# A change to a kernel

A Trainium2 kernel in raw Bass. Each change is traced through the code before it is run; then its result is given, and at the end why.

## The inputs

From the reference program:

~~~python
D_MODEL = 1024
BATCH = 1
SEQ = 256
DEPTH = 1
MEM_LEN = 256
HEAD_DIM = 64
MIX_WIDTH = D_MODEL
DA_WIDTH = MIX_WIDTH // 2
SB_WIDTH = MIX_WIDTH - DA_WIDTH
DA_HEADS = DA_WIDTH // (2 * HEAD_DIM)
DA_V = 2 * HEAD_DIM
SB_HEADS = SB_WIDTH // HEAD_DIM
DA_Q_COLS = DA_HEADS * 2 * HEAD_DIM
DA_K_COLS = DA_HEADS * 2 * HEAD_DIM
DA_V_COLS = DA_HEADS * DA_V
SB_COLS = SB_HEADS * HEAD_DIM
IN_COLS = DA_Q_COLS + DA_K_COLS + DA_V_COLS + 3 * SB_COLS
ROT_DIM = HEAD_DIM // 4
ROPE_THETA = 500000.0
X_HEADS = 4
X_HEAD_DIM = D_MODEL // X_HEADS
D_FF = 4 * D_MODEL
Q_BLOCK = 128
EPS = 1e-6
ROPE_THETA_2 = 10000.0
NORM_EPS = 1e-6
NEG = -1e30
NSA_HEADS = 12
NSA_KV_GROUPS = 3
NSA_HPG = NSA_HEADS // NSA_KV_GROUPS
CMP_BLOCK = 32
CMP_STRIDE = 16
CMP_HIDDEN = 256
SLC_BLOCK = 64
SLC_TOPK = 16
WIN_SIZE = 512
SLC_Q_BLOCK = 64
WIN_Q_BLOCK = 128
DIL_PAIRS = ((128, 1), (512, 4), (2048, 16))
DIL_GROUPS = len(DIL_PAIRS)
DIL_HPG = 4
DIL_HEADS = DIL_GROUPS * DIL_HPG
def setup_inputs(seed=0):
    out = dict(first_inputs(seed))
    for name, value in second_inputs(seed + 1).items():
        if name != "x":
            out[name + "_2"] = value
    return out
def setup_inputs(seed=0):
    import zlib
    import numpy as np
    out = dict(_drawn_inputs(seed))
    spreads = {}
    factors = {'lambda_k1': 3.127,
     'lambda_q2': 3.306,
     'g_subln': 4.834,
     'g_cross': 8.0,
     'g_mem': 8.0,
     'g_mlp': 3.211,
     'norm1_g_2': 7.557,
     'q_norm_a_2': 8.0,
     'k_norm_cmp_2': 8.0,
     'k_norm_slc_2': 8.0,
     'k_norm_win_2': 8.0,
     'cmp_k_pos_2': 5.913,
     'q_norm_b_2': 8.0,
     'k_norm_b_2': 8.0,
     'norm2_g_2': 8.825,
     'cmp_v_pos_2': 6.064}
    for name, (base, spread) in spreads.items():
        noise = np.random.default_rng([zlib.crc32(name.encode()), seed]).standard_normal(out[name].shape)
        drawn = base * np.exp(spread * noise) if base else spread * noise
        out[name] = __import__('jax').numpy.asarray(drawn.astype(out[name].dtype))
    for name, factor in factors.items():
        out[name] = (out[name] * factor).astype(out[name].dtype)
    return out
~~~

## The kernel

This version passes the check below. Parts that the changes do not touch are left out, as marked.

~~~python
import math
from contextlib import ExitStack
import numpy as np
import concourse.bass as bass
from concourse import mybir
D = 1024
S = 256
P = 128
NT = S // P
KT = D // P
HD = 64
EPS = 1e-6
# ... lines 13 to 20 left out
C_ID, C_TRI, C_ONE = 0, 128, 256
# ... lines 22 to 28 left out
def constants():
# ... lines 30 to 49 left out
    for g, (win, dil) in enumerate(DIL):
# ... lines 51 to 56 left out
def build(nc, a, out):
# ... lines 58 to 60 left out
    with ctx:
# ... lines 62 to 67 left out
        LO = [sb(f"w_lo{i}", [P, 4096], f32r) for i in range(2)]
        XH = [sb(f"x_hi{i}", [P, 2048], f32r) for i in range(2)]
        XL = [sb(f"x_lo{i}", [P, 2048], f32r) for i in range(2)]
        xn = sb("xn", [P, NT, D])
        h = sb("h", [P, NT, D])
        gbuf = [sb(f"gain{i}", [P, D]) for i in range(2)]
        cst = sb("cst", [P, C_SMALL])
        mbf = sb("mbf", [P, P + C_ALL - C_SMALL], bf16)
        AR = sb("arena", [P, 16712])
        ST = sb("small", [P, 1710])
        posi = sb("posi", [P, NT], i32)
        PS = ctx.enter_context(nc.psum_tensor("ps", [P, 4096], f32))
        st_at = [0]
        def small(n):
            st_at[0] += n
            assert st_at[0] <= 1710, st_at[0]
            return ST[:, st_at[0] - n:st_at[0]]
        def bank(b, n=1):
            return PS[:, 512 * b:512 * (b + n)]
        ident = cst[:, C_ID:C_ID + P]
        tri = cst[:, C_TRI:C_TRI + P]
        negones = cst[:, C_ONE:C_ONE + P]
        identb = mbf[:, 0:P]
        def maskb(col, n):
            return mbf[:, P + col - C_SMALL:P + col - C_SMALL + n]
        u_qa, u_ka, u_va, u_vs = (AR[:, 1024 * i:1024 * i + 1024].rearrange("p (t c) -> p t c", t=NT)
                                  for i in range(4))
        qaT, kaT, qsT, ksT = (AR[:, 4096 + 1024 * i:5120 + 1024 * i] for i in range(4))
        kmT = AR[:, 8192:10240]
        vm = AR[:, 10240:12288].rearrange("p (t c) -> p t c", t=NT)
        memx = vm
        pr1 = [AR[:, 12288 + 512 * i:12800 + 512 * i] for i in range(4)]
        sbz = [AR[:, 0:768], AR[:, 14336:15104]]
        sba = [AR[:, 768:1536], AR[:, 15104:15872]]
        comb1 = AR[:, 15872:16384]
        sq1 = AR[:, 12288:13312]
        qxT = AR[:, 0:2048]
        u2 = AR[:, 0:2 * GM].rearrange("p (t c) -> p t c", t=NT)
        qT = AR[:, 8520:10056]
        kT = AR[:, 10056:11592]
        qbT = AR[:, 11592:13128]
        kbT = AR[:, 13128:14664]
        kdup = [AR[:, 11592:12360], AR[:, 12360:13128]]
# ... lines 111 to 116 stand in the diff
        ta = AR[:, 14664:16200]
        act_q = AR[:, 14664:15688]
        comb2 = gbuf[1][:, 0:256]
        g45 = AR[:, 8520:9544]
        sq_junk = AR[:, 14664:15688]
        sqb = xn[:, :, :].rearrange("p t c -> p (t c)")[:, 0:1536]
        eps = small(1)
        marks = small(40)
        ss_n, y0_n, nr_n = small(14), small(14), small(14)
        t_nr1, t_nr2 = small(48), small(48)
        rstd_n = small(14)
        r45 = small(2)
        rB, diag = AR[:, 15688:15944], AR[:, 15944:16200]
        den, nmx = small(160), small(160)
        coef = small(4)
        lamv = AR[:, 14848:15104]
        lamp = AR[:, 15104:15232]
        lams = small(2)
        lame = small(2)
        nlam = small(1)
        gsub = small(128)
        ss_s, y0_s, rs_s = small(8), small(8), small(8)
        posf = small(2)
        ang = small(32)
        rn = small(32)
        scs = small(32)
        rp = AR[:, 14336:14848]
        gq = small(6 * 64)
        T1, T2 = gbuf[1][:, 256:384], gbuf[1][:, 384:512]
        ss_h, y0_h, rs_h = small(24), small(24), small(24)
        pe2 = small(32)
        vecs = small(128)
        w2sb = sb("w2sb", [P, 2, 2, 64])
        sgn = small(72)
        smax = small(24)
        cden = small(24)
        dl = [small(24) for _ in range(4)]
        d8 = [small(8) for _ in range(3)]
        cwork = gbuf[0][:, :]
# ... lines 156 to 163 stand in the diff
        x_loaded, mem_loaded, cst_loaded = sem("x_loaded"), sem("mem_loaded"), sem("cst_loaded")
        msk_loaded, misc_loaded = sem("msk_loaded"), sem("misc_loaded")
        gain_loaded = [sem(f"gain_loaded{i}") for i in range(7)]
        out_stored = sem("out_stored")
        hi_done = sem("hi_done")
        lo_done = sem("lo_done")
        lo_first = sem("lo_first")
        w1_loaded = sem("w1_loaded")
        raw_used = sem("raw_used")
        strip_done = sem("strip_done")
        evac_done = sem("evac_done")
        tb_done = sem("tb_done")
        tb_hi = sem("tb_hi")
        tb_evac = sem("tb_evac")
        xn_ready = sem("xn_ready")
        norm_sq = sem("norm_sq")
        norm_used = sem("norm_used")
        src_ready = sem("src_ready")
        masks_ready = sem("masks_ready")
        rope_arg = sem("rope_arg")
        rope_sin = sem("rope_sin")
        lam_arg, lam_exp = sem("lam_arg"), sem("lam_exp")
        qk_ready = sem("qk_ready")
        sc_done = sem("sc_done")
        mx_done = sem("mx_done")
        ex_done = sem("ex_done")
        tr_done = sem("tr_done")
        pt_done = sem("pt_done")
        pv_done = sem("pv_done")
        post_done = sem("post_done")
        sub_sq, sub_y0 = sem("sub_sq"), sem("sub_y0")
        z_done, z_ln = sem("z_done"), sem("z_ln")
        z_sp, z_cum, z_at, z_pv = sem("z_sp"), sem("z_cum"), sem("z_at"), sem("z_pv")
        up_evac = sem("up_evac")
        sq_ready = sem("sq_ready")
        a_hi, a_lo = sem("a_hi"), sem("a_lo")
        hn_sq, hn_ss, hn_y0, hn_done = sem("hn_sq"), sem("hn_ss"), sem("hn_y0"), sem("hn_done")
        at_ready, ge_arg, ge_exp, hid_ready = (sem("at_ready"), sem("ge_arg"), sem("ge_exp"),
                                               sem("hid_ready"))
        kc_ss, kc_y0, kc_ready = sem("kc_ss"), sem("kc_y0"), sem("kc_ready")
        sg_arg, sg_exp = sem("sg_arg"), sem("sg_exp")
        cs_arg, cs_exp, pc_ready = sem("cs_arg"), sem("cs_exp"), sem("pc_ready")
# ... lines 206 to 213 left out
        dve_step = sem("dve_step")
# ... lines 215 to 239 left out
        for c, mode in enumerate(("tok", "tok", "tok", "T", "T", "tok")):
            col_strip(a["w_in"], 512 * c, 512, mode, 0)
        for c in range(4):
            col_strip(a["w_xkv"], 512 * c, 512, "T" if c < 2 else "tok", 1)
        for c in range(2):
            row_strip([(a["w_out"], 512 * c), (a["w_out"], 512 * c + 256)], 0, 4 * c, c == 0, c == 1)
        for c in range(2):
            col_strip(a["w_xq"], 512 * c, 512, "T", 1)
# ... lines 248 to 251 left out
        IN2 = len(strips)
# ... lines 253 to 270 left out
        W1_PARTS = [(kT.rearrange("p (k n) -> p k n", n=256), "cmp_k_w1_2", 8, 6),
# ... lines 272 to 274 left out
                    (AR[:, 16200:16712].rearrange("p (k n) -> p k n", n=256), "cmp_v_w1_2", 12, 2),
                    (xn[:, 1, 512:1024].rearrange("p (k n) -> p k n", n=256), "cmp_v_w1_2", 14, 2)]
        half_of = {}
        for n, (_, _, s) in enumerate(halves):
# ... lines 279 to 282 left out
        for s, d in enumerate(strips):
            if d["mode"] in ("tok", "T"):
                d["pair"] = 2 * (turn % 2) if not 6 <= s <= 9 else 2 * (s == 7)
                turn += 1
                banks = [d["pair"], d["pair"] + 1]
# ... lines 288 to 292 left out
            if d["mode"] in ("tok", "T") or d["last"]:
# ... lines 294 to 297 left out
        BANKED = [s for s, d in enumerate(strips) if d.get("last")]
        GAIN_OF = {11: 2, 15: 3, IN2 + 16: 6}
        def yb_bank(b):
            return 4 + (TB_Y2 + 4 + b) % 4
# ... lines 302 to 307 left out
        for t, hs in [(0, (0, 1)), (0, (2, 3)), (1, (0,)), (1, (1,)), (1, (2,)), (1, (3,))]:
            w = P * (t + 1)
            segs = []
            for hh in hs:
                for c in range(2):
                    r = slice(64 * c, 64 * c + 64)
                    segs.append(dict(
                        row=64 * c, qk=[(qaT[r, 256 * hh + P * t:256 * hh + P * t + P], kaT[r, 256 * hh:256 * hh + w])],
                        mask=[(w - P, maskb(C_CAUS, P))],
                        v=[u_va[:, k, P * hh:P * hh + P] for k in range(t + 1)], vw=P))
            units.append(dict(kind="diff", t=t, hs=hs, w=w, segs=segs, pr=pr1))
        U_X = len(units)
        for t in range(NT):
            for pair in range(2):
                segs = []
                for hh in (2 * pair, 2 * pair + 1):
                    segs.append(dict(
                        row=0, qk=[(qxT[:, 256 * k + P * t:256 * k + P * t + P], kmT[:, 256 * k:256 * k + 256])
                            for k in (2 * hh, 2 * hh + 1)],
                        mask=[], v=[vm[:, k, 256 * hh:256 * hh + 256] for k in range(NT)], vw=256))
                units.append(dict(kind="cross", t=t, hs=(2 * pair, 2 * pair + 1), w=256, segs=segs, pr=pr1))
        U_A = len(units)
        for t in range(NT):
            w = P * (t + 1)
            n = 4 if t == 0 else 2
            for u in range(12 // n):
                hs = tuple(range(n * u, n * u + n))
                segs = []
                for hh in hs:
                    r = slice(64 * (hh % 2), 64 * (hh % 2) + 64)
                    g = hh // 4
                    segs.append(dict(
                        row=r.start, qk=[(qbT[r, 256 * (hh // 2) + P * t:256 * (hh // 2) + P * t + P],
                             kbT[r, 256 * (hh // 2):256 * (hh // 2) + w])],
                        mask=[(0, maskb(C_DIL + 384 * g + P * t, w))],
                        v=[u2[:, k, VB + 64 * hh:VB + 64 * hh + 64] for k in range(t + 1)], vw=64))
                units.append(dict(kind="dil", t=t, hs=hs, w=w, segs=segs, pr=pr2))
        U_N = len(units)
        for t in range(NT):
            w = P * (t + 1)
            for u in range(6 if t == 0 else 12):
                hs = (2 * u, 2 * u + 1) if t == 0 else (u,)
                segs = []
                for hh in hs:
                    r = slice(64 * (hh % 2), 64 * (hh % 2) + 64)
                    g = hh // 4
                    for b, vcol in ((0, VS), (1, VW)):
                        kc = 768 * b + 256 * g
                        segs.append(dict(
                            row=r.start, qk=[(qT[r, 256 * (hh // 2) + P * t:256 * (hh // 2) + P * t + P], kT[r, kc:kc + w])],
# ... lines 358 to 360 left out
        NU = len(units)
# ... lines 362 to 379 left out
        def _(sp):
# ... lines 381 to 384 left out
            for n, name in enumerate(("lambda_q1", "lambda_q2", "lambda_k1", "lambda_k2")):
                misc.append((lamv[:, 64 * n:64 * n + 64], a[name][0].partition_broadcast(P)))
            misc.append((gsub, a["g_subln"][0].partition_broadcast(P)))
            for n, name in enumerate(("q_norm_a_2", "k_norm_slc_2", "k_norm_win_2", "q_norm_b_2",
                                      "k_norm_b_2", "k_norm_cmp_2")):
                misc.append((gq[:, 64 * n:64 * n + 64], a[name][0].partition_broadcast(P)))
            for n, name in enumerate(("cmp_k_pos_2", "cmp_v_pos_2")):
                misc.append((vecs[16 * n:16 * n + 16, :], a[name][0].rearrange("(t q) d -> t (q d)", q=2)))
            for n, name in enumerate(("cmp_k_w2_2", "cmp_v_w2_2")):
# ... lines 394 to 396 left out
            for n, (src, size, s) in enumerate(halves):
                if n in W1_AT:
                    sp.wait_ge(norm_used, 4)
                    sp.wait_ge(tb_done, 32)
                    for dst, kv, k0, nk in W1_PARTS[2 * W1_AT.index(n):2 * W1_AT.index(n) + 2]:
                        src1 = a[kv][0].rearrange("(k p) n -> p k n", p=P)[:, k0:k0 + nk, :]
# ... lines 403 to 409 left out
                if n >= 3:
# ... lines 411 to 416 left out
                    elif n - 3 == RAW_W1:
                        sp.wait_ge(raw_used, 1)
# ... lines 419 to 425 left out
                if n == 4:
                    sp.dma_start(AR[:, 0:C_ALL - C_SMALL], a["cst"][:, C_SMALL:C_ALL]).then_inc(msk_loaded, 16)
# ... lines 428 to 430 left out
            for b in range(4):
                t, c = b // 2, slice(512 * (b % 2), 512 * (b % 2) + 512)
# ... lines 433 to 436 left out
        def _(pool):
            for s in range(NS):
# ... lines 439 to 451 left out
                for q, n in enumerate(half_of[s]):
# ... lines 453 to 455 left out
                    for i, (c0, c1) in enumerate(parts):
# ... lines 457 to 463 left out
        def _(act):
            chain = [0]
            def link(ins):
                chain[0] += 1
                ins.then_inc(act_step, 1)
                act.wait_ge(act_step, chain[0])
            def norm_stats(i, src):
                if i == 1:
                    act.wait_ge(norm_used, i)
                junk = AR[:, 4096:5120] if i == 0 else sq_junk
# ... lines 474 to 476 left out
                c = slice(2 * i, 2 * i + 2)
# ... lines 478 to 480 left out
            def hi(s, part=None):
# ... lines 482 to 485 left out
                for q, n in enumerate(half_of[s]):
# ... lines 487 to 492 left out
            tb = [0]
            fill = [0]
            def fill_hi():
                buf, done = FILLS[fill[0]]
                act.wait_ge(strip_done, done)
                for b in range(4):
                    t, kh = b // 2, b % 2
                    act.wait_ge(tb_done, tb[0] + 1)
                    dst = XH[buf][:, 1024 * kh:1024 * kh + 1024].rearrange("p (k u) -> p k u", u=S)
                    src = bank(4 + tb[0] % 4).rearrange("p (k u) -> p k u", u=P)
                    nc.scalar.activation(dst[:, :, P * t:P * t + P], src, ACT.Copy).then_inc(tb_hi, 1)
                    tb[0] += 1
                fill[0] += 1
            def exps(n):
# ... lines 507 to 512 left out
                for i in range(last + 1):
                    c = slice(u["w"] * i, u["w"] * i + u["w"])
# ... lines 515 to 528 left out
            act.wait_ge(tb_done, 4)
# ... lines 530 to 537 left out
            tb[0] += 4
# ... lines 539 to 545 left out
            for half in range(2):
                if half == 0:
                    hi(9, 0)
                js = (2 * half, 2 * half + 1)
# ... lines 550 to 558 left out
                if half == 0:
# ... lines 560 to 563 left out
                for j in (2 * half, 2 * half + 1):
# ... lines 565 to 568 left out
                hi(10 + half)
# ... lines 570 to 585 left out
            def mlp(base, a0, abuf, before):
                for i in range(2, 16):
                    hi(base + i)
                    for j in range(8):
                        if up_strip(0, j) == i - 2:
                            act.wait_ge(sq_ready, a0 + j + 1)
                            act.wait_ge(strip_done, down_strip(base, j - 2) + 1 if j >= 2 else before)
                            c = slice(1024 * (j % 2), 1024 * (j % 2) + 1024)
# ... lines 594 to 639 left out
            for n in range(U_A, NU):
# ... lines 641 to 651 left out
            tb[0] = TB_Y2
# ... lines 653 to 667 left out
        def _(dve):
# ... lines 669 to 672 left out
            def link(ins):
                chain[0] += 1
                ins.then_inc(dve_step, 1)
                dve.wait_ge(dve_step, chain[0])
# ... lines 677 to 692 left out
            tb = [0]
            fill = [0]
# ... lines 695 to 706 left out
            def fill_lo():
                buf, done = FILLS[fill[0]]
                dve.wait_ge(strip_done, done)
                for b in range(4):
                    t, kh = b // 2, b % 2
                    dve.wait_ge(tb_hi, 4 * fill[0] + b + 1)
                    c = slice(1024 * kh, 1024 * kh + 1024)
                    dst = XL[buf][:, c].rearrange("p (k u) -> p k u", u=S)[:, :, P * t:P * t + P]
                    sub = XH[buf][:, c].bitcast(f32).rearrange("p (k u) -> p k u", u=S)[:, :, P * t:P * t + P]
                    src = bank(4 + tb[0] % 4).rearrange("p (k u) -> p k u", u=P)
                    V.tensor_tensor(dst, src, sub, ALU.subtract).then_inc(tb_evac, 1)
                    tb[0] += 1
                fill[0] += 1
            def tb_take(fn, last=None):
                dve.wait_ge(tb_done, tb[0] + 1)
                fn(bank(4 + tb[0] % 4)).then_inc(tb_evac, 1)
                tb[0] += 1
                dve.wait_ge(tb_evac, tb[0])
            def evac(s, dst, scale=None, rows=None, rb=False):
                d = strips[s]
                dve.wait_ge(strip_done, s + 1)
                src = bank(d["pair"], 2)
# ... lines 729 to 746 left out
            def residual(s, gain):
                r = BANKED.index(s)
                for b in range(4):
                    t, c = b // 2, slice(512 * (b % 2), 512 * (b % 2) + 512)
# ... lines 751 to 765 left out
            def broadcast_rstd(i, dst):
                for t in range(NT):
                    x = V.tensor_scalar(diag[:, P * t:P * t + P], ident, rstd_n[:, 2 * i + t:2 * i + t + 1], None,
# ... lines 769 to 778 left out
            for b in range(4):
                t, c = b // 2, slice(512 * (b % 2), 512 * (b % 2) + 512)
# ... lines 781 to 788 left out
            V.tensor_copy(mbf[:, P:], AR[:, 0:C_ALL - C_SMALL]).then_inc(masks_ready, 1)
            V.tensor_copy(identb, ident).then_inc(masks_ready, 1)
# ... lines 791 to 835 left out
            for x, dst, scale in ((0, qaT, 0.125), (1, kaT, 1.0)):
                for b in range(2):
                    tb_take(lambda src: V.tensor_scalar(dst[:, 512 * b:512 * b + 512], src, scale, None, ALU.mult))
# ... lines 839 to 875 left out
            dve.wait_ge(tb_done, 8)
# ... lines 877 to 891 left out
            for half in range(2):
                for j in (2 * half, 2 * half + 1):
# ... lines 894 to 896 left out
                if half == 0:
                    sub_norm()
                evac(8 + half, vm[:, :, 512 * half:512 * half + 512])
# ... lines 900 to 925 left out
            def activate(j, done, a0, abuf, i=None):
# ... lines 927 to 937 left out
                c = slice(1024 * (j % 2), 1024 * (j % 2) + 1024)
# ... lines 939 to 986 left out
                link(V.tensor_tensor(va, va, vb, ALU.add))
                dve.wait_ge(hn_y0, i + 1)
                newton(rs_h[:, 0:2 * heads], ss_h[:, 0:2 * heads], y0_h[:, 0:2 * heads], HD)
                r = bc(rs_h[:, 0:2 * heads].rearrange("p (t m) -> p t m", t=NT).unsqueeze(3), [P, NT, heads, HD])
                for o in outs:
                    link(V.tensor_tensor(o, va, r, ALU.mult))
                signal(hn_done, 1)
            def u2_evac(c):
                evac(IN2 + c, u2[:, :, 512 * c:512 * c + strips[IN2 + c]["w"]], rows=r45)
            def dup_views(buf):
                v = buf.rearrange("p (t g d c) -> p t g d c", t=NT, g=3, d=2)
                return [v[:, :, :, 0, :], v[:, :, :, 1, :]]
            u2_evac(0)
            u2_evac(1)
            x = u2[:, :, QA:QA + 768].rearrange("p t (m c) -> p t m c", c=HD)
            head_norm(0, QA, 12, 0, [x])
            u2_evac(2)
            for kv, col in ((0, KC), (1, VC)):
                for o in dup_views(cdup[:, 768 * kv:768 * kv + 768]):
                    link(V.tensor_copy(o, u2[:, :, col:col + 192].rearrange("p t (g c) -> p t g c", g=3)))
            signal(at_ready, 1)
            u2_evac(3)
            gv = sgn.rearrange("p (t c) -> p t c", t=NT)
            V.tensor_scalar(gv, u2[:, :, GA:GA + 36], -80.0, None, ALU.max).then_inc(sg_arg, 1)
            tb_take(lambda src: V.tensor_copy(pe2, src[:, 0:32]))
            for b in range(3):
                dve.wait_ge(tb_done, tb[0] + 1)
                src = bank(4 + tb[0] % 4)
                link(V.tensor_copy(kc2[0:64, 512 * b:512 * b + 512], src[0:64, :]))
                V.tensor_copy(kc2[64:128, 512 * b:512 * b + 512].rearrange("p (g u) -> p g u", u=S)[:, :, 0:S - 1],
                              src[64:128, :].rearrange("p (g u) -> p g u", u=S)[:, :, 1:S]).then_inc(tb_evac, 1)
                tb[0] += 1
                dve.wait_ge(tb_evac, tb[0])
            for kv in range(2):
                at = AT[:, 720 * kv:720 * kv + 720].rearrange("p (y g c) -> p y g c", y=16, g=3)
                src = kc2[:, 768 * kv:768 * kv + 768].rearrange("p (g c y z) -> p y g c z", g=3, y=8, z=2)
                for th in range(2):
                    pe = pe2[:, 16 * kv + 8 * th:16 * kv + 8 * th + 8]
                    link(V.tensor_tensor(at[:, 8 * th:8 * th + 8], src[:, :, :, th:th + CMP_N, 0],
                                         bc(pe.unsqueeze(2).unsqueeze(2), [P, 8, 3, CMP_N]), ALU.add))
            signal(at_ready, 1)
            for b in range(3):
                tb_take(lambda src: V.tensor_scalar(qT[:, 512 * b:512 * b + 512], src, 0.125, None, ALU.mult))
# ... lines 1030 to 1036 stand in the diff
            V.tensor_scalar(hu, hg, -2.0 * math.sqrt(2.0 / math.pi), 80.0, ALU.mult, ALU.min).then_inc(ge_arg, 1)
            dve.wait_ge(ge_exp, 1)
            link(V.tensor_scalar(hu, hu, 1.0, None, ALU.add))
            link(V.reciprocal(hu, hu))
            V.tensor_tensor(hx, hx, hu, ALU.mult).then_inc(hid_ready, 1)
            u2_evac(5)
# ... lines 1043 to 1051 stand in the diff
            link(V.tensor_tensor(kt_, kcn, kcn, ALU.mult))
            V.tensor_reduce(ss_h[0:15, 0:3], kt_.rearrange("p (g c) -> p g c", g=3), AX.X, ALU.add).then_inc(kc_ss, 1)
            for b in range(3):
                tb_take(lambda src: V.tensor_copy(kT[:, 512 * b:512 * b + 512], src))
            dve.wait_ge(kc_y0, 1)
            newton(rs_h[0:15, 0:3], ss_h[0:15, 0:3], y0_h[0:15, 0:3], HD)
            k3 = kcn.rearrange("p (g c) -> p g c", g=3)
            link(V.tensor_tensor(k3, k3, bc(rs_h[0:15, 0:3].unsqueeze(2), [15, 3, HD]), ALU.mult))
            link(V.tensor_tensor(k3, k3, bc(gq[0:15, 320:384].unsqueeze(1), [15, 3, HD]), ALU.mult))
            kd = kcd.rearrange("p (g d c) -> p g d c", g=3, d=2)
            t3 = kt_.rearrange("p (g c) -> p g c", g=3)
            cc, sn = cst[0:15, C_KCC:C_KCC + 32], cst[0:15, C_KCS:C_KCS + 32]
            for z in range(2):
                mine, other = k3[:, :, 32 * z:32 * z + 32], k3[:, :, 32 - 32 * z:64 - 32 * z]
                link(V.tensor_tensor(t3[:, :, 0:32], mine, bc(cc.unsqueeze(1), [15, 3, 32]), ALU.mult))
                link(V.tensor_tensor(t3[:, :, 32:64], other, bc(sn.unsqueeze(1), [15, 3, 32]), ALU.mult))
                for d in range(2):
                    link(V.tensor_tensor(kd[:, :, d, 32 * z:32 * z + 32], t3[:, :, 0:32], t3[:, :, 32:64],
                                         ALU.add if z else ALU.subtract))
            signal(kc_ready, 1)
# ... lines 1072 to 1078 stand in the diff
            dve.wait_ge(sg_exp, 1)
            link(V.tensor_scalar(sgn, sgn, 1.0, None, ALU.add))
            link(V.reciprocal(sgn, sgn))
            s4 = scb[:, :].rearrange("p (t m c) -> p t m c", t=NT, m=12)
            s3 = scb[:, :].rearrange("p (s c) -> p s c", c=CMP_N)
            cma = cst[:, C_CMA:C_CMA + 30].rearrange("p (t c) -> p t c", t=NT)
            cmm = cst[:, C_CMM:C_CMM + 30].rearrange("p (t c) -> p t c", t=NT)
            tb_take(lambda src: V.tensor_tensor(
                s4, src[:, 0:384].rearrange("p (t m c) -> p t m c", t=NT, m=12)[:, :, :, 0:15],
                bc(cma.unsqueeze(2), [P, NT, 12, CMP_N]), ALU.add))
            link(V.tensor_reduce(smax, s3, AX.X, ALU.max))
            V.tensor_tensor(s3, s3, bc(smax.unsqueeze(2), [P, 24, CMP_N]), ALU.subtract).then_inc(cs_arg, 1)
            link(V.memset(pc, 0.0))
            dve.wait_ge(cs_exp, 1)
            link(V.tensor_reduce(cden, s3, AX.X, ALU.add))
            link(V.reciprocal(cden, cden))
            g4 = sgn.rearrange("p (t m b) -> p t m b", t=NT, b=3)
            c3 = cden.rearrange("p (t m) -> p t m", t=NT)
            link(V.tensor_tensor(c3, c3, g4[:, :, :, 0], ALU.mult))
            link(V.tensor_tensor(s4, s4, bc(cmm.unsqueeze(2), [P, NT, 12, CMP_N]), ALU.mult))
            V.tensor_tensor(pc.rearrange("p (s c) -> p s c", c=32)[:, :, 0:15], s3,
                            bc(cden.unsqueeze(2), [P, 24, CMP_N]), ALU.mult).then_inc(pc_ready, 1)
            u2_evac(8)
            tb_take(lambda src: V.tensor_copy(pcT[:, 0:512], src))
            tb_take(lambda src: V.tensor_copy(pcT[:, 512:768], src[:, 0:256]))
            signal(pc_ready, 1)
            for b in range(3):
                t, c = divmod(512 * b, 768)
                if c + 512 <= 768:
                    tb_take(lambda src: V.tensor_copy(xn[:, t, c:c + 512], src))
                else:
                    dve.wait_ge(tb_done, tb[0] + 1)
                    src = bank(4 + tb[0] % 4)
                    link(V.tensor_copy(xn[:, t, c:768], src[:, 0:768 - c]))
                    V.tensor_copy(xn[:, t + 1, 0:c + 512 - 768], src[:, 768 - c:512]).then_inc(tb_evac, 1)
                    tb[0] += 1
                    dve.wait_ge(tb_evac, tb[0])
            for b in range(3):
                tb_take(lambda src: V.tensor_scalar(qbT[:, 512 * b:512 * b + 512], src, 0.125, None, ALU.mult))
            for b in range(3):
                tb_take(lambda src: V.tensor_copy(kbT[:, 512 * b:512 * b + 512], src))
            def post_nsa(n, u):
                k = len(u["segs"])
# ... lines 1122 to 1140 left out
            def gate_evac(g):
                s = IN2 + 9 + g
                dve.wait_ge(strip_done, s + 1)
                src = bank(strips[s]["pair"], 2).rearrange("p (t c) -> p t c", t=NT)
# ... lines 1145 to 1165 left out
            def hook2(i):
# ... lines 1167 to 1175 left out
                if i == NU:
# ... lines 1177 to 1180 left out
            unit_loop(U_A, NU, lambda n, u: (post_nsa if u["kind"] == "nsa" else post_dil)(n, u), hook2)
# ... lines 1182 to 1184 left out
            for b in range(4):
                t, n = b // 2, b % 2
                bank_wait(3, b)
                c = slice(512 * n, 512 * n + 512)
# ... lines 1189 to 1201 left out
        def _(pe):
            T = nc.tensor
            tb = [0]
# ... lines 1205 to 1209 left out
            def switch_rows(last):
                row_n[0] += 1
                last.then_inc(row_step, 1)
                pe.wait_ge(row_step, row_n[0])
            def three(dst, xh, xl, wh, wl, start, stop, w_stationary):
                pairs = [(xh, wh), (xh, wl), (xl, wh)] if not w_stationary else [(xh, wh), (xl, wh), (xh, wl)]
                for i, (x, w) in enumerate(pairs):
                    l, r = (w, x) if w_stationary else (x, w)
                    last = T.matmul(dst, l, r, start=start and i == 0, stop=stop and i == 2)
# ... lines 1219 to 1224 left out
            def strip(s, first=0, last=None, fill_waits={}, i=None):
# ... lines 1226 to 1244 left out
                b0 = 4 + 2 * (d["j"] % 2) if m == "up" else d.get("pair", 0)
                for n_step, (o, k) in enumerate(steps[first:last]):
                    if n_step in fill_waits:
                        pe.wait_ge(tb_evac, fill_waits[n_step])
# ... lines 1249 to 1259 left out
                    elif m in ("T", "up"):
# ... lines 1261 to 1279 left out
            def tb_bank():
                n = tb[0]
                if n >= 4:
                    pe.wait_ge(tb_evac, n - 3)
                tb[0] += 1
                return bank(4 + n % 4)
            def fill(k, posts={}):
                for b in range(4):
                    if b in posts:
                        pe.wait_ge(post_done, posts[b])
                    t, kh = b // 2, b % 2
                    pe.wait_ge(xn_ready, 4 * fills[0] + b + 1)
                    dst = tb_bank()
                    for q in range(4):
                        c = P * (4 * kh + q)
                        last = T.transpose(dst[:, P * q:P * q + P], xn[:, t, c:c + P], ident)
                    last.then_inc(tb_done, 1)
                fills[0] += 1
            def broadcast_rstd(dst):
                bcasts[0] += 1
                pe.wait_ge(diag_ready, 2 * bcasts[0])
                T.matmul(dst[:, 0:S], negones, diag, start=True, stop=True).then_inc(rb_done, 1)
            def head_T(src, n_pairs):
                for b in range(n_pairs // 2):
                    dst = tb_bank()
                    for q in range(4):
                        pair, t = 2 * b + q // 2, q % 2
                        last = T.transpose(dst[:, P * q:P * q + P], src(pair, t), ident)
                    last.then_inc(tb_done, 1)
            def unit_loop(n0, n1, hook):
                for i in range(n0, n1 + 2):
                    if i < n1:
# ... lines 1312 to 1315 left out
                        for si, sg in sorted(enumerate(u["segs"]), key=lambda e: e[1]["row"]):
                            if rows is not None and sg["row"] != rows:
# ... lines 1318 to 1322 left out
                            rows = sg["row"]
                            dst = bank(4 + i % 2)[:, u["w"] * si:u["w"] * si + u["w"]]
                            nq = len(sg["qk"])
                            for x, (q, k) in enumerate(sg["qk"]):
                                last = T.matmul(dst, q, k, start=x == 0, stop=x == nq - 1 and not sg["mask"])
                            for c, m in sg["mask"]:
                                last = T.matmul(dst[:, c:c + m.shape[1]], identb, m, start=False, stop=True)
# ... lines 1330 to 1332 left out
                    if n0 <= i - 1 < n1:
# ... lines 1334 to 1336 left out
                        for q in range(4):
                            last = T.transpose(bank(6)[:, P * q:P * q + P],
                                               units[i - 1]["pr"][(i - 1) % 2][:, P * q:P * q + P], ident)
                        last.then_inc(tr_done, 1)
                    if i - 2 >= n0:
# ... lines 1342 to 1348 left out
                        for si, sg in enumerate(u["segs"]):
                            for k in range(nk):
                                c = u["w"] * si + P * k
                                last = T.matmul(bank(7)[:, sg["vw"] * si:sg["vw"] * si + sg["vw"]],
                                                pt[:, c:c + P], sg["v"][k], start=k == 0, stop=k == nk - 1)
                        last.then_inc(pv_done, 1)
            def row_strips(s):
                strip(s, fill_waits={0: tb[0] - 3, 8: tb[0] - 1})
                pe.wait_ge(tb_evac, tb[0])
                strip(s + 1)
            def mlp_products(s0, s1):
                strip(s0)
                broadcast_rstd(bank(0))
                strip(s0 + 1)
                pe.wait_ge(rb_taken, bcasts[0])
                strip(s0 + 2)
                with pe.Fori(0, MLP_TURNS) as i:
                    for s in range(s0 + 3, s0 + 7):
                        strip(s, i=i)
                ups[0] += 2 * (MLP_TURNS - 1)
                a_n[0] += 2 * (MLP_TURNS - 1)
                strip(s1 - 1)
            pe.wait_ge(cst_loaded, 16)
            fill(0)
            strip(0, fill_waits={0: tb[0] - 2, 8: tb[0]})
            strip(1)
            strip(2)
            strip(3)
            broadcast_rstd(bank(4))
            pe.wait_ge(rb_taken, 1)
            fill(1)
            pe.wait_ge(qk_ready, 2)
            for u in (u_qa, u_ka):
                head_T(lambda pair, t: u[:, t, P * pair:P * pair + P], 4)
            strip(4)
            strip(5)
            pe.wait_ge(masks_ready, 2)
            pe.wait_ge(tb_evac, tb[0])
            pe.wait_ge(evac_done, strips[2]["evac"])
            def hook1(i):
                strip(6 + i // 4, 8 * (i % 4), 8 * (i % 4) + 8)
            unit_loop(0, U_X, hook1)
            def z_scores(j):
# ... lines 1392 to 1394 left out
                for hh in range(2):
                    if hh:
                        switch_rows(last)
                    r = slice(64 * hh, 64 * hh + 64)
                    for kt in range(2):
                        w = S - P * kt
                        c = 512 * kt + w * hh
                        T.matmul(b[:, c:c + w], ksT[r, S * j + P * kt:S * j + P * kt + P],
                                 qsT[r, S * j + P * kt:S * j + S], start=hh == 0, stop=True, skip_group_check=True)
                        last = T.matmul(b[:, c:c + P], identb, maskb(C_STR, P), start=False, stop=True,
                                        skip_group_check=True)
                last.then_inc(z_done, 1)
            def z_sums(j):
                pe.wait_ge(z_sp, j + 1)
                b, sp = bank(4 + 2 * (j % 2), 2), sbz[j % 2]
                for hh in range(2):
                    T.matmul(b[:, S * hh:S * hh + S], tri, sp[:, S * hh:S * hh + S], start=False, stop=True,
                             skip_group_check=True)
                    T.matmul(b[:, S * hh + P:S * hh + S], negones, sp[:, 512 + P * hh:512 + P * hh + P],
                             start=False, stop=True, skip_group_check=True)
                    last = T.matmul(b[:, 512 + P * hh:512 + P * hh + P], tri, sp[:, 512 + P * hh:512 + P * hh + P],
                                    start=False, stop=True, skip_group_check=True)
                last.then_inc(z_cum, 1)
            def z_out(j):
                pe.wait_ge(z_at, j + 1)
                w = sba[j % 2]
                for hh in range(2):
                    c = 64 * (2 * j + hh)
                    T.matmul(bank(2)[:, c:c + 64], w[:, S * hh:S * hh + P], u_vs[:, 0, c:c + 64], start=True, stop=True)
                    T.matmul(bank(3)[:, c:c + 64], w[:, S * hh + P:S * hh + S], u_vs[:, 0, c:c + 64],
                             start=True, stop=False)
                    last = T.matmul(bank(3)[:, c:c + 64], w[:, 512 + P * hh:512 + P * hh + P],
# ... lines 1427 to 1429 left out
            for half in range(2):
                z_scores(2 * half)
                z_scores(2 * half + 1)
                strip(8 + half, 0, 12)
                z_sums(2 * half)
                z_sums(2 * half + 1)
                strip(8 + half, 12)
                pe.wait_ge(evac_done, strips[7]["evac"])
                z_out(2 * half)
                z_out(2 * half + 1)
            fill(2)
            row_strips(10)
            fill(3)
            pe.wait_ge(tb_evac, tb[0])
            strip(12)
            broadcast_rstd(bank(7))
            strip(13)
            pe.wait_ge(evac_done, strips[13]["evac"])
            unit_loop(U_X, U_A, lambda i: None)
            fill(4, {3: U_A})
            row_strips(14)
            fill(5)
            pe.wait_ge(tb_evac, tb[0])
            mlp_products(MLP1, IN2)
            pe.wait_ge(up_evac, 8)
            fill(6)
            strip(IN2, fill_waits={0: tb[0] - 2, 8: tb[0]})
            for c in range(1, 4):
                strip(IN2 + c)
            dst = tb_bank()
            pe.wait_ge(misc_loaded, 16 * 16)
            T.transpose(dst[:, 0:32], vecs[0:32, :], ident[0:32, 0:32]).then_inc(tb_done, 1)
            pe.wait_ge(at_ready, 1)
            cd = [cdup[:, 768 * i:768 * i + 768].rearrange("p (t g c) -> p t g c", t=NT, g=3) for i in range(2)]
            head_T(lambda pair, t: cd[pair // 3][:, t, pair % 3, :], 6)
            pe.wait_ge(hn_done, 1)
            head_T(lambda pair, t: u2[:, t, QA + P * pair:QA + P * pair + P], 6)
            strip(IN2 + 4)
            pe.wait_ge(at_ready, 2)
            dst = tb_bank()
            pe.wait_ge(w1_loaded, 16 * len(W1_PARTS))
            raw_wait(pe, RAW_W1)
# ... lines 1472 to 1488 stand in the diff
                for g in range(3):
                    for i in range(1 if kv == 0 else 4):
                        o = dst[32 * i:32 * i + 15, 256 * kv + 64 * g:256 * kv + 64 * g + 64]
                        for half in range(2):
                            c = 90 * kv + 45 * half + 15 * g
                            last = T.matmul(o, hx[:, c:c + 15], w2sb[:, kv, half, :], start=half == 0, stop=half == 1)
            last.then_inc(tb_done, 1)
            pe.wait_ge(hn_done, 3)
            kd = [b.rearrange("p (t g c) -> p t g c", t=NT, g=3) for b in kdup]
            head_T(lambda pair, t: kd[pair // 3][:, t, pair % 3, :], 6)
            strip(IN2 + 6)
            pe.wait_ge(kc_ready, 1)
            dst = tb_bank()
            for g in range(3):
                last = T.transpose(dst[:, 16 * g:16 * g + 15], kcd[:, P * g:P * g + P], ident[0:15, 0:15])
            last.then_inc(tb_done, 1)
# ... lines 1505 to 1519 stand in the diff
            for lo4, hi4 in ((0, 4), (4, 6)):
                dst = tb_bank()
                for q in range(lo4, hi4):
                    last = T.transpose(dst[:, P * (q - lo4):P * (q - lo4) + P], pc[:, P * q:P * q + P], ident)
                last.then_inc(tb_done, 1)
# ... lines 1525 to 1542 stand in the diff
            pe.wait_ge(hn_done, 5)
            head_T(lambda pair, t: u2[:, t, KB + P * pair:KB + P * pair + P], 6)
            pe.wait_ge(tb_evac, tb[0])
            def hook2(i):
                k = (i - U_A) % 14
                if i - U_A < 28:
                    strip(IN2 + 11 + (i - U_A) // 14, 16 * k // 14, 16 * (k + 1) // 14)
            unit_loop(U_A, NU, hook2)
            assert tb[0] == TB_Y2, tb[0]
            fill(7, {2: NU})
            row_strips(IN2 + 13)
            fill(8)
            row_strips(IN2 + 15)
            fill(9)
            pe.wait_ge(tb_evac, tb[0])
            mlp_products(MLP2, NS)
def _pieces():
    rest, out = 2 * math.pi, []
    for bits in (8, 9, 9):
        e = math.floor(math.log2(rest))
        q = 2.0 ** (e - bits + 1)
        p = math.floor(rest / q) * q
        out.append(p)
        rest -= p
# ... lines 1567 to 1573 stand in the diff
        "cmp_k_pos_2", "cmp_k_w1_2", "cmp_k_w2_2", "cmp_v_pos_2", "cmp_v_w1_2", "cmp_v_w2_2",
        "q_norm_b_2", "k_norm_b_2", "w_o_a_2", "w_o_b_2", "w_out_2", "norm2_g_2", "w_up_2", "w_down_2"]
def kernel(**inputs):
    import numpy as _np
    import concourse.bacc as _bacc
    from concourse import mybir as _mybir
    from concourse.bass_utils import run_bass_kernel_spmd as _run
    nc = _bacc.Bacc("TRN2", target_bir_lowering=False, num_devices=1, dynamic_dma_scratch_size=1024)
    arrays, aps = {}, {}
    for name in _INS:
        v = _np.ascontiguousarray(inputs[name])
        arrays[f"in_{name}"] = v
        aps[name] = nc.dram_tensor(f"in_{name}", v.shape, _mybir.dt.from_np(v.dtype), kind="ExternalInput").ap()
    arrays["in_cst"] = constants()
    aps["cst"] = nc.dram_tensor("in_cst", arrays["in_cst"].shape, _mybir.dt.float32, kind="ExternalInput").ap()
    out = nc.dram_tensor("out", (1, S, D), _mybir.dt.float32, kind="ExternalOutput").ap()
    build(nc, aps, out)
    r = _run(nc, [arrays], core_ids=[0])
    return r.results[0]["out"]
~~~

## The check

Each version is built for the chip and then run in the instruction-level simulator with its race detector on. The run must end, and the outputs must be finite and agree with the reference within bounds. A version can fail by a data race, a semaphore race, a deadlock, NaN or inf, wrong values, a read of memory that it has not written, or a refusal by the build. The simulator fills memory that was never written with NaN and refuses most reads of bytes that still belong to an earlier tile.

## Change 1, to the kernel above

~~~diff
--- before.py
+++ after.py
@@ -111,6 +111,7 @@
         cdup = AR[:, 13128:14664]
         kc2 = AR[:, 11592:13128]
         AT = AR[:, 13128:14568]
+        vcB = AR[:, 13128:13896]
         pc = AR[:, 11592:12360]
         pcT = AR[:, 12360:13128]
         pr2 = [AR[:, 14664 + 512 * i:15176 + 512 * i] for i in range(4)]
@@ -156,8 +157,8 @@
         hx, hu, hg = cwork[:, 0:180], cwork[:, 180:360], cwork[:, 360:540]
         kcn = cwork[0:15, 0:192]
         kcd = cwork[0:15, 192:576]
-        vcr = cwork[:, 576:768]
-        kcT = cwork[:, 768:816]
+        kcB = cwork[:, 576:672]
+        hrow = cwork[:, 768:1024]
         ktmp = cwork[:, 816:1008]
         scb = gbuf[1][:, 512:872]
         raw_loaded = [sem(f"raw_loaded{i}") for i in range(3)]
@@ -1030,7 +1031,17 @@
             head_norm(1, KS, 3, 1, dup_views(kdup[0]))
             head_norm(2, KW, 3, 2, dup_views(kdup[1]))
             u2_evac(4)
-            tb_take(lambda src: V.tensor_copy(hx, src[:, 0:180]))
+            link(V.memset(hrow, 0.0))
+            dve.wait_ge(tb_done, tb[0] + 1)
+            src = bank(4 + tb[0] % 4)
+            link(V.tensor_copy(hrow[0:45, :], src[0:45, 0:256]))
+            V.tensor_copy(hrow[64:109, :], src[64:109, 0:256]).then_inc(tb_evac, 1)
+            tb[0] += 1
+            V.memset(vcB, 0.0)
+            V.memset(kcB, 0.0)
+            tb_take(lambda src: V.tensor_copy(
+                hx.rearrange("p (v h c) -> p h v c", v=2, h=2),
+                src[:, 0:256].rearrange("p (h v c) -> p h v c", h=2, v=2)[:, :, :, 0:45]))
             link(V.tensor_tensor(hg, hx, hx, ALU.mult))
             link(V.tensor_scalar(hg, hg, 0.044715, 1.0, ALU.mult, ALU.add))
             link(V.tensor_tensor(hg, hg, hx, ALU.mult))
@@ -1043,9 +1054,11 @@
             dve.wait_ge(tb_done, tb[0] + 1)
             src = bank(4 + tb[0] % 4)
             link(V.tensor_copy(kcn, src[0:15, 0:192]))
+            vg = vcB.rearrange("p (g i c) -> p g i c", g=3, i=4)
+            vsrc = src[:, 256:448].rearrange("p (g c) -> p g c", g=3)
             for i in range(3):
-                link(V.tensor_copy(vcr[32 * i:32 * i + 15, :], src[32 * i:32 * i + 15, 256:448]))
-            V.tensor_copy(vcr[96:111, :], src[96:111, 256:448]).then_inc(tb_evac, 1)
+                link(V.tensor_copy(vg[32 * i:32 * i + 15, :, i, :], vsrc[32 * i:32 * i + 15]))
+            V.tensor_copy(vg[96:111, :, 3, :], vsrc[96:111]).then_inc(tb_evac, 1)
             tb[0] += 1
             dve.wait_ge(tb_evac, tb[0])
             kt_ = ktmp[0:15, :]
@@ -1072,7 +1085,13 @@
             x = u2[:, :, QB:QB + 768].rearrange("p t (m c) -> p t m c", c=HD)
             head_norm(3, QB, 12, 3, [x])
             u2_evac(6)
-            tb_take(lambda src: V.tensor_copy(kcT[:, :], src[:, 0:48]))
+            dve.wait_ge(tb_done, tb[0] + 1)
+            src = bank(4 + tb[0] % 4)[:, 0:48].rearrange("p (g c) -> p g c", g=3)[:, :, 0:15]
+            kb = kcB.rearrange("p (g z c) -> p g z c", g=3, z=2)
+            link(V.tensor_copy(kb[0:64, :, 0, 0:15], src[0:64]))
+            V.tensor_copy(kb[64:128, :, 1, 0:15], src[64:128]).then_inc(tb_evac, 1)
+            tb[0] += 1
+            dve.wait_ge(tb_evac, tb[0])
             signal(kc_ready, 1)
             head_norm(4, KB, 12, 4, [u2[:, :, KB:KB + 768].rearrange("p t (m c) -> p t m c", c=HD)])
             u2_evac(7)
@@ -1472,17 +1491,20 @@
             w1 = [[RAW[RAW_W1 % 3][:, 256 * k:256 * k + 256] for k in range(8)], []]
             for place, name, _, nk in W1_PARTS:
                 w1[name == "cmp_v_w1_2"] += [place[:, k, :] for k in range(nk)]
-            for kv in range(2):
-                for half in range(2):
-                    o = dst[:, 90 * kv + 45 * half:90 * kv + 45 * half + 45]
-                    for k in range(16):
-                        w = w1[kv][k][:, P * half:P * half + P]
-                        last = T.matmul(o, w, AT[:, 720 * kv + 45 * k:720 * kv + 45 * k + 45],
-                                        start=k == 0, stop=k == 15)
-                if kv == 0:
-                    last.then_inc(raw_used, 1)
+            for k in range(16):
+                for kv in range(2):
+                    last = T.matmul(dst[64 * kv:64 * kv + 45, 0:256], AT[:, 720 * kv + 45 * k:720 * kv + 45 * k + 45],
+                                    w1[kv][k], start=k == 0, stop=k == 15)
+                    if k == 7 and kv == 0:
+                        last.then_inc(raw_used, 1)
             last.then_inc(tb_done, 1)
-            strip(IN2 + 5)
+            strip(IN2 + 5, 0, 8)
+            pe.wait_ge(tb_evac, tb[0])
+            dst = tb_bank()
+            for half in range(2):
+                last = T.transpose(dst[:, P * half:P * half + 109], hrow[0:109, P * half:P * half + P], ident[0:109, 0:109])
+            last.then_inc(tb_done, 1)
+            strip(IN2 + 5, 8)
             pe.wait_ge(hid_ready, 1)
             dst = tb_bank()
             for kv in range(2):
@@ -1505,15 +1527,11 @@
             strip(IN2 + 7)
             pe.wait_ge(kc_ready, 2)
             dst = tb_bank()
-            for odd in range(2):
-                if odd:
-                    switch_rows(last)
-                for hh, t in [(hh, t) for hh in range(odd, 12, 2) for t in range(NT)]:
-                    r = slice(64 * (hh % 2), 64 * (hh % 2) + 64)
-                    c = 16 * (12 * t + hh)
-                    q = qT[r, 256 * (hh // 2) + P * t:256 * (hh // 2) + P * t + P]
-                    last = T.matmul(dst[:, c:c + 15], q, kcT[r, 16 * (hh // 4):16 * (hh // 4) + 15],
-                                    start=True, stop=True)
+            for t in range(NT):
+                for pair in range(6):
+                    c = 16 * (12 * t + 2 * pair)
+                    last = T.matmul(dst[:, c:c + 32], qT[:, 256 * pair + P * t:256 * pair + P * t + P],
+                                    kcB[:, 32 * (pair // 2):32 * (pair // 2) + 32], start=True, stop=True)
             last.then_inc(tb_done, 1)
             strip(IN2 + 8)
             pe.wait_ge(pc_ready, 1)
@@ -1525,18 +1543,11 @@
             strip(IN2 + 9)
             pe.wait_ge(pc_ready, 2)
             dsts = [tb_bank() for _ in range(3)]
-            for row in range(4):
-                if row:
-                    switch_rows(last)
-                for b, dst in enumerate(dsts):
-                    for q in (row, row + 4):
-                        t, hh = divmod(8 * b + q, 12)
-                        r = slice(32 * row, 32 * row + 15)
-                        g = hh // 4
-                        last = T.matmul(dst[:, 64 * q:64 * q + 64], pcT[r, P * (3 * t + g):P * (3 * t + g) + P],
-                                        vcr[r, 64 * g:64 * g + 64], start=True, stop=True)
-                    if row == 3:
-                        last.then_inc(tb_done, 1)
+            for b, dst in enumerate(dsts):
+                for q in (2 * b, 2 * b + 1):
+                    last = T.matmul(dst[:, 256 * (q % 2):256 * (q % 2) + 256], pcT[:, P * q:P * q + P],
+                                    vcB[:, 256 * (q % 3):256 * (q % 3) + 256], start=True, stop=True)
+                last.then_inc(tb_done, 1)
             pe.wait_ge(hn_done, 4)
             head_T(lambda pair, t: u2[:, t, QB + P * pair:QB + P * pair + P], 6)
             strip(IN2 + 10)
@@ -1567,7 +1578,7 @@
     return out + [float(np.float32(rest))]
 TWO_PI = _pieces()
 PI_LOW = float(np.nextafter(np.float32(math.pi), np.float32(0)))
-TB_Y2 = 57
+TB_Y2 = 58
 _INS = ["x", "mem", "positions", "g_mix", "w_in", "lambda_q1", "lambda_k1", "lambda_q2", "lambda_k2",
         "g_subln", "w_out", "g_cross", "g_mem", "w_xq", "w_xkv", "w_xo", "g_mlp", "w_up", "w_down",
         "g_final", "norm1_g_2", "w_in_2", "q_norm_a_2", "k_norm_cmp_2", "k_norm_slc_2", "k_norm_win_2",
~~~

### Trace

1. The hunks, in order.
- `vcB` names AR 13128:13896, inside `cdup`, `AT` and `kbT`.
- `vcr` and `kcT` go. `kcB` is gbuf[0] 576:672 and `hrow` is gbuf[0] 768:1024, over `ktmp`.
- DVE: the hidden layer is copied to `hrow`, two memsets follow, and `hx` comes from a second bank.
- DVE: the value rows go to `vcB`, block by block.
- DVE: `kcT` becomes two half copies into `kcB`.
- PE: the W1 products use output rows 64*kv. `raw_used` moves, strip IN2+5 is split and one bank of transposes is added.
- PE: compressed scores use 12 full-row matmuls.
- PE: compressed values use 6 full-row matmuls.
- `TB_Y2` goes from 57 to 58.

2. W1 products. For each k, `AT` [128,45] is stationary and `w1[kv][k]` [128,256] moves. The output is [45,256] at partitions 0:45 for kv=0 and 64:109 for kv=1. Does the interleaved `start` at kv=1 clear kv=0's bits? The Trainium skill (PSUM page) limits the clear to the bank and the quadrants written. Those are quadrants 0-1 against 2-3, so both sums survive. The output is 1 KiB wide, within one bank.

3. `raw_used`: RAW holds k=0..7 of kv=0. The increment sits on the matmul with k=7 and kv=0, the last reader. Matmuls complete in program order, so SP may reload from there.

4. `hrow`. The memset is linked, the copy of rows 0:45 is linked, and the copy of rows 64:109 raises `tb_evac`. PE executes `pe.wait_ge(tb_evac, tb[0])` before transposing rows 0:109. Rows 45:64 are zero, so no NaN is read. Each half writes columns 128*half to 128*half+109. The view (h v c) with c=64, cut to 0:45, reads 0:45 and 64:109 of each half. `hx` gets column 90v+45h+c, which the w2 matmul expects in `c = 90 * kv + 45 * half + 15 * g`. Later `ktmp` writes follow DVE's wait on the transposes' `tb_done`.

5. Can the split strip block? Its first 8 steps need the strip's weights. After them PE waits only for DVE's hrow copies, which need the W1 `tb_done` and `u2_evac(4)`, both produced earlier. ACT's position of `hi(IN2 + 5)` relative to its `ge_arg` wait is left out, so no cycle can be shown.

6. `vcB` over `AT`: the memset comes after `dve.wait_ge(tb_done, tb[0] + 1)` for the W1 bank, hence after the last reader of `AT`. The following `tb_take` waits on a later DVE completion before the copies into blocks start. `kcB` ends at 672, clear of `hg` (540) and `kcd` (576).

7. Value blocks: `vg[32*i:32*i+15, :, i, :]` fills row block i, column block i of each group, and the rest is zero. `pcT` for q=3t+g has head i on rows 32i..32i+15, with row 15 of each block zero through `memset(pc)`. For q=0, 3 and 5, `q % 3` is 0, 0 and 2, and the output lands at flat column 256q, equal to 64*(12t+4g+i). That matches the copies to `xn`. `kbT` overwrites `vcB` only after `tb_take`s that follow these products.

8. Scores: pair 0 reads `kcB` 0:32, pair 5 reads 64:96. Rows 0:64 feed z=0 and rows 64:128 feed z=1, and the cross blocks are zero. Output columns start at 16*(12t+2*pair), and the last ends at 384. The removed `switch_rows` calls separated row groups, and all rows are used now. `signal(kc_ready, 1)` follows the waited copies.

9. Bank count on PE. The fills and heads before block two are 4+4+4, then fills 2 to 5 bring 28 and fill 6 brings 32. Then: vecs 33, cdup 36, q 39, W1 40, hrow transposes 41, w2 42, kdup 45, kc 46, scores 47, pc 49, values 52, qb 55, kb 58. The assertion on `TB_Y2` holds, and DVE gains the matching increment.

10. Does anything depend on the count modulo 4 without naming `TB_Y2`? `fill(7, {2: NU})` does: the key b=2 picks which transposed bank waits for `post_done` NU. With 57, b=0,1,2,3 take banks 5,6,7,4. Bank 7 is the PV output, `bank(7)[:, sg["vw"] * si...]`, and b=2 is exactly bank 7. The sibling `fill(4, {3: U_A})` begins at 20, where b=3 is bank 7, so the key follows the bank.

11. With 58, b=0 takes 4+58%4 = bank 6, b=1 takes bank 7, b=2 bank 4 and b=3 bank 5. The wait for `post_done` NU now stands before bank 4, one step after the write to bank 7. What else orders b=1? `tb_bank` with n=59 waits `tb_evac` >= 56, already met because PE waited for 58 before the units. The other wait is `xn_ready` >= 4*7+1+1 = 30.

12. Does `xn_ready` 30 imply the last post? At b=1, t=0: the needed xn rows belong to token tile 0. Units run t=0 first, and the final unit is t=1, head 11, so tile 0 does not need its result. DVE's `hook2` has an `if i == NU:` branch, before the loop's final trip, but its body is left out, as is the point where `xn_ready` rises. If tile 0 is announced there, PE issues the last PV into bank 7, does b=0 in bank 6, then transposes over bank 7 while DVE still has to read unit NU-1. PE's `tr_done`, `pt_done` and `pv_done` chain gives no order with that DVE read.

13. Bank 6 at b=0: the last PV needed the transposed probabilities copied out, so that bank should be free, though its wait line is left out. The `yb_bank` expression uses `TB_Y2` and shifts with it.

14. Weighing: block-diagonal algebra, the row layout and the counts hold. The stale key in `fill(7, {2: NU})` leaves the reuse of bank 7 unguarded, except by an `xn_ready` whose data does not depend on the last unit. The forecast is an unordered PE write against DVE's read of bank 7, reported as a data race before any wrong values are compared. The remaining doubt is the unseen place of the `xn_ready` signal.

Verdict before the run: it fails with a data race (chance of passing: 20 in 100).

### Result

The version failed with a data race.

~~~text
PsumBankConflict: PSUM bank conflict (core 0): DVE READ(ps) and the earlier PE WRITE(ps) both use PSUM bank 7, partitions 0-31, and nothing orders them: the earlier instruction is PE instruction #3691 and engine DVE is only synchronized with PE instructions through #3683.
Prior Instruction I-6688 :  PE Matmult out=[dt.float32@ps_set+3968:[[4096, 128], [1, 128]]] in=[dt.float32@cst_set:[[644, 128], [1, 128]], dt.float32@xn_set+896:[[2048, 128], [1, 128]]] start_tensor_calc=True stop_tensor_calc=True is_transpose=True tile_size=(128, 128) tile_position=(0, 0)  update:S[tb_done]++1
Current Instruction I-2922 : DVE TensorTensor wait:S[dve_step]>=293 out=[dt.float32@gain1_set:[[1024, 128], [1, 128]]] in=[dt.float32@ps_set+3584:[[4096, 128], [1, 128]], dt.float32@small_set+515:[[1710, 128], [1, 2], [0, 64]]] op=AluOpType.mult  update:S[post_done]++1
~~~

## Trying a fix

Steps 10 to 12 found this fault. The earlier PE transpose writes `ps` 3968 from `xn` 896, the last quarter of b=1 in `fill(7, {2: NU})`; DVE's post reads bank 7 from 3584. `TB_Y2 = 58` requires `post_done` at key 1, before that bank.

~~~diff
--- before.py
+++ after.py
@@ -1561,5 +1561,5 @@
             unit_loop(U_A, NU, hook2)
             assert tb[0] == TB_Y2, tb[0]
-            fill(7, {2: NU})
+            fill(7, {1: NU})
             row_strips(IN2 + 13)
             fill(8)
~~~

Count 58 gives banks 6, 7, 4 and 5, so key 1 puts the wait for NU posts before the first transpose into bank 7 and orders every DVE read there. The last post needs only products that PE has already issued, so a deadlock is unlikely. `fill(4, {3: U_A})` still meets bank 7 and the counts stay equal. The remaining risk is a fault in the left-out lines or in the values, hidden by the early stop. Chance of passing: 88 in 100.

The patched version passed the check.

The patched version passes, which confirms that key 1 closes the conflict on bank 7; it was not run on a chip. It is a cure: the wait stands where the reuse begins, and what goes is only the overlap of the b=1 transposes with the last post. The forecast's "needs only products that PE has already issued" guesses at left-out post lines, though the run ended. No run tested the other hunks alone.

## Why change 1 failed

The rule comes from the code: PV products land in `bank(7)`, so PE must wait for the post of unit `NU` - 1 before `fill` puts transposes there. With `TB_Y2 = 57`, trip b = 2 of `fill(7, {2: NU})` took that bank, and its `post_done` wait protected it.

A chip could give wrong results too. The Trainium skill's PSUM page says a TensorE write and a VectorE read in one bank and quadrant at the same time raise `PSUM_COLLISION`, and the read mostly returns wrong data. If the transposes land before the read, they overwrite unread products.

The trace in hindsight. The forecast was right. Steps 10 and 11 decided it, and both hold. Recounting the 58 banks, the start of `fill(4)` at 20, the `tb_evac` value 56 and the `xn_ready` value 30 gives the same numbers. Step 7 calls 256q equal to 64*(12t+4g+i), which holds only for i = 0; head i's columns begin 64*i further on, and the match with the copies to `xn` stands.

Step 12 rested on the left-out `hook2` body and the unseen place of the `xn_ready` signals. The message settles that doubt: nothing ordered the read after or before the transposes. Step 12's "Units run t=0 first" holds only within each kind: the "dil" units of t=1 stand before the "nsa" units of t=0. The final unit is still t=1, head 11, so the argument stands. Step 5's list of what the `hrow` copies need is short: the two head norms before them in DVE's order also wait for ACT, at `dve.wait_ge(hn_y0, i + 1)`. Step 5 also left ACT's `hi(IN2 + 5)` order open. The patched version, which keeps the split strip, passed the simulator, so no deadlock arose there. Step 13 left a bank 6 wait line unseen, and that same pass reported no conflict. The trace named no second fault.

To carry over. When a change adds or removes a turn in a rotating set of PSUM banks, recompute which bank each later turn takes, and check that every wait keyed to a fixed turn still stands before the bank it protects, even when the asserted total has been updated.
